# A change to a kernel

A Trainium2 kernel in Tile. Each change is traced through the code before it is run; then its result is given, and at the end why.

## The inputs

From the reference program:

~~~python
D_MODEL = 1024
BATCH = 1
SEQ = 1024
DEPTH = 1
DEC_BATCH = 8
DEC_SEQ = 1
PAST_LEN = 4096
PAGE_SIZE = 128
N_HEADS_A = 8
HEAD_DIM_A = 64
D_ATTN = N_HEADS_A * HEAD_DIM_A
DILATED_PATTERNS = ((128, 1), (512, 4), (2048, 16))
MAX_WINDOW = 2048
NUM_BUCKETS = 32
MAX_DISTANCE = 2048
N_HEADS_B = 16
HEAD_DIM_B = 64
D_INNER = N_HEADS_B * HEAD_DIM_B
N_SSM_GROUPS = 2
HEADS_PER_GROUP = N_HEADS_B // N_SSM_GROUPS
D_STATE = 128
CONV_WIDTH = 4
SSD_CHUNK = 128
D_XBC = D_INNER + 2 * N_SSM_GROUPS * D_STATE
D_MIX = D_ATTN + D_INNER
D_IN_PROJ = 3 * D_ATTN + D_INNER + D_XBC + N_HEADS_B
N_MEM = 256
N_HEADS_X = 4
HEAD_DIM_X = D_MODEL // N_HEADS_X
D_FF = ((8 * D_MODEL // 3 + 127) // 128) * 128
EPS = 1e-6
NEG_INF = -1e30
kernel_name = "hymba_dilated_ssd_macaron_step"
~~~

The reference program's inputs, by name, type and shape:

~~~text
x_prompt: float32 [1, 1024, 1024]
x_sample: float32 [8, 1, 1024]
cache_win_k: float32 [1, 8, 2048, 8, 64]
cache_win_v: float32 [1, 8, 2048, 8, 64]
cache_conv: float32 [1, 8, 3, 1536]
state_ssm: float32 [1, 8, 16, 64, 128]
cache_mem_k: float32 [1, 8, 256, 4, 256]
cache_mem_v: float32 [1, 8, 256, 4, 256]
mem_prompt: float32 [1, 256, 1024]
rel_bias: float32 [32, 8]
g_ffn1: float32 [1, 1024]
w1_gate: float32 [1, 1024, 2816]
w1_up: float32 [1, 1024, 2816]
w1_down: float32 [1, 2816, 1024]
g_mix: float32 [1, 1024]
w_in: float32 [1, 1024, 4112]
conv_w: float32 [1, 4, 1536]
conv_b: float32 [1, 1536]
dt_bias: float32 [1, 16]
a_log: float32 [1, 16]
d_skip: float32 [1, 16]
g_ssm: float32 [1, 1024]
w_out: float32 [1, 1536, 1024]
g_mem: float32 [1, 1024]
w_ck: float32 [1, 1024, 1024]
w_cv: float32 [1, 1024, 1024]
g_cross: float32 [1, 1024]
w_cq: float32 [1, 1024, 1024]
w_co: float32 [1, 1024, 1024]
g_ffn2: float32 [1, 1024]
w2_gate: float32 [1, 1024, 2816]
w2_up: float32 [1, 1024, 2816]
w2_down: float32 [1, 2816, 1024]
g_final: float32 [1024]
~~~

## The kernel

This version passes the check below. Parts that the changes do not touch are left out, as marked.

~~~python
import math
from contextlib import ExitStack, nullcontext
import numpy as np
import concourse.bass as bass
import concourse.tile as tile
from concourse import mybir
from concourse._compat import with_exitstack
F32 = mybir.dt.float32
F32R = mybir.dt.float32r
I32 = mybir.dt.int32
AF = mybir.ActivationFunctionType
OP = mybir.AluOpType
# ... lines 13 to 16 left out
T = SEQ + NDEC
DM = 1024
DFF = 2816
KD = DM // 128
EPS = 1e-6
NEG = -1e30
TGS = ((0, 344), (344, 344), (688, 344))
NTT = SEQ // 128
PA = 388
GR = ((0, PA), (PA, PA), (2 * PA, T - 2 * PA))
# ... lines 27 to 29 left out
FACTOR_ENG = "PPPPDDPPPPPPDP"
SQUARE_ENG = "DAAAAAADAAA"
WEIGHT_DVE = "0600075424654875"
ROWS = ("g_ffn1", "g_mix", "g_cross", "g_ffn2", "g_mem", "g_ssm", "conv_b", "conv_w", "g_final")
# ... lines 34 to 38 left out
def _shape_constants():
# ... lines 40 to 43 left out
    one = (np.arange(32)[:, None] == _bucket(d)[None]) & (c > 0)[None]
# ... lines 45 to 48 left out
    hot[:32] = np.concatenate([one, oned], 1)
    hot[32:, :RP] = lnc
    row = np.arange(128)
    heads = ((row % 8)[:, None] == (np.arange(512) // 64)[None]) & (row % 32 < 16)[:, None]
    tok = np.where(row % 32 < 16, row % 32 // 8 * 4 + row // 32, -1)
    tokens = np.stack([tok, row // 8], 1)[:, :, None] == np.arange(8)
# ... lines 55 to 58 left out
def tile_step(ctx, tc, a, o):
# ... lines 60 to 67 left out
    st = {}
    def phase(es, side="left", **pools):
        for key, bufs in pools.items():
            st["n"] = st.get("n", 0) + 1
            st[key] = es.enter_context(tc.tile_pool(name=f"{key}{st['n']}", bufs=bufs, side=side, reuse_waits="tile"))
# ... lines 73 to 75 left out
        tag, bufs = (("x1", 4), ("x1", 4), ("x2", 2), ("x3", 2))[k // 2]
# ... lines 77 to 83 left out
    sq_, acc_, g1_, u1_ = ring("tu", 4, PA), ring("ts", 3, PA), ring("tg", 2, PA), ring("tv", 2, 344)
    ip = sq_(128).bitcast(I32)
    nc.gpsimd.iota(ip, pattern=[[1, 128]], base=0, channel_multiplier=-1)
    ident = cp.tile([128, 128], F32, name="ident")
    nc.vector.tensor_scalar(ident, ip, 0.0, None, op0=OP.is_equal)
    triu = cp.tile([128, 128], F32, name="triu")
    nc.vector.tensor_scalar(triu, ip, 0.0, None, op0=OP.is_ge)
    one_d = cp.tile([128, 1], F32, name="one_d")
    nc.vector.memset(one_d, 1.0 / DM)
    one_g = cp.tile([128, 1], F32, name="one_g")
    nc.vector.memset(one_g, 1.0 / 512)
# ... lines 95 to 97 left out
    def PT(name="pt"):
        return pp.tile([128, 4, 128], F32, name=name, tag="t", bufs=2)
    def PO(name="po"):
        return pp.tile([128, 512], F32, name=name, tag="o", bufs=1)
    pair = ExitStack()
    def banks(shape, bufs):
        pair.close()
        st["n"] = st.get("n", 0) + 1
        st["pair"] = pair.enter_context(tc.tile_pool(name=f"pair{st['n']}", bufs=bufs, space=PSUM, reuse_waits="tile"))
        st["shape"], st["bufs"] = shape, bufs
# ... lines 108 to 110 left out
    banks((128, 512), 2)
    flat = lambda p: p.rearrange("p a b -> p (a b)")
    cols = {name: i * 8 for i, name in enumerate(ROWS[:6])}
    cols["g_final"] = 108
    vin = sq_(128)[:116]
    nc.scalar.dma_start(vin, a["rows"])
    gv = cp.tile([128, 116], F32, name="gv")
    pv = PT("pv")
    nc.tensor.transpose(pv[:, 0, :116], vin, ident[:116, :116])
# ... lines 120 to 123 left out
    def rstd(out, ms):
        pn, n = out.shape
        v, y, w = (cp.tile([128, 12], F32, name=nm, tag=nm, bufs=4)[:pn, :n] for nm in ("rs_v", "rs_y", "rs_w"))
        nc.vector.tensor_scalar(v, ms, EPS, None, op0=OP.add)
        nc.vector.tensor_scalar(w.bitcast(I32), v.bitcast(I32), 1, None, op0=OP.logical_shift_right)
        nc.vector.tensor_scalar(y.bitcast(I32), w.bitcast(I32), -1.0, float(0x5f3759df), op0=OP.mult, op1=OP.add)
        for i in range(3):
# ... lines 131 to 137 stand in the diff
        pf = flat(PT("prow"))
        for j in range(parts):
            q = min(j * w, n - w)
# ... lines 141 to 150 stand in the diff
    def norm(g, **kw):
        return {"g": g, "xh": [A(f"xh{k}") for k in range(KD)], "xl": [A(f"xl{k}") for k in range(KD)], **kw}
    def nstat(N, x, k, ti, eng=nc.gpsimd):
        t0, n = N["groups"][ti]
        s = slice(t0, t0 + n)
        acc = N["acc"][ti]
        q = N["sq"](n) if k else acc
        nc.scalar.activation(q, x[k][:, s], AF.Square)
# ... lines 159 to 165 stand in the diff
        nc.vector.scalar_tensor_tensor(l, x[k][:, s], g, h.bitcast(F32), op0=OP.mult, op1=OP.subtract)
    def wt(name, dt):
        return wp.tile([128, 1024], dt, name=name, tag="w", bufs=4)
    def wload(src, dve=0, dst=None):
        raw = wp.tile([128, 1040], F32, name="wr", tag="wr", bufs=2)
# ... lines 171 to 175 left out
        hi, lo = dst or (wt(nm, F32R) for nm in ("wh", "wl"))
        nc.scalar.copy(hi[:, :w], raw[:, :w])
# ... lines 178 to 192 left out
    P0, P1, R = (slice(t0, t0 + n) for t0, n in GR)
    NR = GR[2][1]
    MATS = ("B11", "B21", "B22", "T2", "T3", "T1", "T4")
    def pair_of(q, name, n):
        return tuple(q.tile([128, n], F32R, name=name + i) for i in "hl")
    def put(dst, src, eng):
        nc.scalar.copy(dst[0], src)
        eng.tensor_sub(dst[1], src, dst[0].bitcast(F32))
    def factors(es, side, F, names):
        phase(es, side, fr=1)
        for nm in names:
            n, w = (KD, NR) if nm == "R" else (KD // 2, PA)
            F[nm] = [pair_of(st["fr"], f"{nm}{k}", w) for k in range(n)]
# ... lines 206 to 232 stand in the diff
            normed(b, x, g, r, k, R)
            put(F["R"][k], b, nc.gpsimd if k % 2 else nc.vector)
    SUMS = {"S1": ("A21", "A22", OP.add), "S2": ("S1", "A11", OP.subtract), "S3": ("A11", "A21", OP.subtract),
            "S4": ("A12", "S2", OP.subtract)}
    def two(n):
        t = wt("fw", F32R)
        return t[:, :n], t[:, n:2 * n]
    def split(hl, src, like=lambda t: t):
        hi, lo = like(hl[0]), like(hl[1])
        st["turn"] = not st.get("turn")
        nc.scalar.copy(hi, src)
        (nc.vector if st["turn"] else nc.gpsimd).tensor_sub(lo, src, hi.bitcast(F32))
# ... lines 245 to 249 left out
    def three(ps, w, j, v, start, stop):
        js = slice(j * 128, (j + 1) * 128)
        for i, (l, m) in enumerate(((w[0], v[0]), (w[0], v[1]), (w[1], v[0]))):
            nc.tensor.matmul(ps, l[:, js], m, start=bool(start and not i), stop=bool(stop and i == 2), skip_group_check=True)
    ORDER = (("A11", 0, "B11", True), ("S2", 1, "T2", False), ("A12", 0, "B21", False), ("S3", 1, "T3", False),
# ... lines 255 to 261 stand in the diff
            if not m:
                return wt("fs", F32)
            if not held:
                held.append(rp.tile([128, T], F32, name="fs", tag="r"))
            return held[0]
        sets = [[PD("fb") for _ in range(3)] + [PO("fb")], [flat(PT("fb")) for _ in range(2)] + [PS("fb"), PS("fb")]]
        cut = lambda p: p[:, :2 * NR].rearrange("p (i t) -> p i t", t=NR)
        sets = [([p[:, :PA] for p in q[:3]], cut(q[3])) for q in sets]
        for bk, _ in sets:
            h = F["B11"][0][0]
            nc.tensor.matmul(bk[1], h[:, :128], h, start=True, stop=True, skip_group_check=True)
        def bank_set():
            st["set"] = not st.get("set")
            return sets[st["set"]]
# ... lines 276 to 280 left out
        def gate_up(m):
            q = m % 2
            g_, u_ = raw_(cols_of(wg, m * 128)), raw_(cols_of(wu, m * 128))
# ... lines 284 to 294 left out
            def rest(name, w):
                i = name in ("A21", "A22")
                first, last = name in ("A11", "A22"), name in ("A12", "A21")
                for j in range(4):
                    three(rb[:, int(i)], w, j, F["R"][j + (4 if name in ("A12", "A22") else 0)], first and j == 0, last and j == 3)
            def rest_end():
# ... lines 301 to 303 left out
                put(Hd["R"][q], hr, nc.vector)
            def evac(name):
                if name == "A11":
                    nc.scalar.copy(b2, b1)
                elif name == "S2":
                    e["U2"] = acc_(PA)
                    nc.scalar.copy(e["U2"], b2)
                elif name == "A12":
                    e["g0"] = g1_(PA)
                    nc.scalar.activation(e["g0"], b1, AF.Silu)
                elif name == "S3":
                    e["U3"] = acc_(PA)
                    nc.scalar.copy(e["U3"], b2)
                elif name == "S1":
                    e["u1"] = sq_(PA)
                    nc.vector.tensor_add(e["u1"], b3, e["U3"])
                elif name == "S4":
                    g1, u1 = g1_(PA), e["u1"]
# ... lines 322 to 324 left out
                    if Hd["plain"]:
                        put(Hd["B22" if q else "B12"], u1, nc.vector)
                    elif q:
                        b12, t1 = Hd["b"]
                        nc.vector.tensor_sub(t1, u1, t1)
                        put(Hd["T2"], t1, nc.vector)
                        put(Hd["B22"], u1, nc.gpsimd)
                        nc.vector.tensor_sub(b12, u1, b12)
                        put(Hd["T3"], b12, nc.gpsimd)
                elif name == "A22":
                    u0, u1 = sq_(PA), e["u1"]
                    nc.vector.scalar_tensor_tensor(u0, b2, 0.5, e["g0"], op0=OP.mult, op1=OP.mult)
                    put(Hd["B21" if q else "B11"], u0, nc.vector)
                    if Hd["plain"]:
                        pass
                    elif q:
                        t2 = Hd["b"][1]
                        nc.vector.tensor_sub(u0, u0, t2)
                        put(Hd["T4"], u0, nc.gpsimd)
                    else:
                        nc.vector.tensor_sub(u0, u1, u0)
                        put(Hd["T1"], u0, nc.gpsimd)
                        Hd["b"] = (u1, u0)
            late = m == 0
            early = {}
            for name, b, f, first in ORDER:
                if late and name == "A21":
# ... lines 352 to 354 left out
                w = early.pop(name, None) or mat(name)
                if f:
                    for j in range(4):
                        three(bk[b], w, j, F[f][j], first and j == 0, j == 3)
                if f:
                    evac(name)
# ... lines 361 to 366 stand in the diff
        def down(m0):
            ra, rb_ = (raw_(wd[m * 128:(m + 1) * 128]) for m in (m0, m0 + 1))
            sums = sums_of(1)
            twice = lambda t: t.rearrange("p (i c) -> p i c", i=2)
            for c in range(2):
# ... lines 372 to 379 left out
                def need(name):
# ... lines 381 to 384 left out
                    elif name in ("A12", "A22"):
                        pair(("A12", "A22"), wb)
                    else:
                        i = 0 if name in ("S1", "S2") else 2
                        for j, nm in enumerate((("S1", "S2"), ("S3", "S4"))[i // 2]):
                            add_up(nm, t, sums[:, (i + j) * 256:(i + j + 1) * 256])
                        pair(("S1", "S2") if i == 0 else ("S3", "S4"), sums[:, i * 256:(i + 2) * 256])
                U = []
                for u in range(2):
                    bk, r2 = bank_set()
                    U.append({"b": bk, "x": (x[2 * c + u], x[2 * c + u + 4]), "r": r2, "j": u})
                def evac(name, e):
                    b1, b2, b3 = e["b"]
                    xa, xb = e["x"]
                    add = nc.vector.tensor_add
                    if name == "A11":
                        nc.scalar.copy(b2, b1)
                    elif name == "S2":
                        add(xa[:, P1], xa[:, P1], b2)
                    elif name == "A12":
                        add(xa[:, P0], xa[:, P0], b1)
                    elif name == "S3":
                        add(xb[:, P1], xb[:, P1], b2)
                    elif name == "S1":
                        add(xb[:, P1], xb[:, P1], b3)
                    elif name == "S4":
                        add(xa[:, P1], xa[:, P1], b3)
                    elif name == "A22":
                        add(xb[:, P0], xb[:, P0], b2)
                def evac_r(name, e):
# ... lines 415 to 417 left out
                    elif name == "A22":
# ... lines 419 to 431 left out
        def down_last(m0):
            W = {}
            for i in range(2):
                t = raw_(wd[(m0 + i) * 128:(m0 + i + 1) * 128])
                for h, raw in enumerate((t[:, :512], t[:, 512:])):
                    W[i, h] = tuple(st["lw"].tile([128, 512], F32R, name=f"lw{j}", tag=f"lw{j}", bufs=4) for j in "hl")
                    put(W[i, h], raw, nc.gpsimd)
            for ti, (t0, n) in enumerate(GR):
                s = slice(t0, t0 + n)
                V = Hd["R"] if ti == 2 else (Hd[("B11", "B12")[ti]], Hd[("B21", "B22")[ti]])
                for b in range(KD):
# ... lines 443 to 445 left out
                    fin(b, ti)
        last = DFF // 128 - 2
        for m in range(0, DFF // 128, 2):
            for nm in MATS if m < last else ("B11", "B12", "B21", "B22"):
                Hd[nm] = tuple(hid(nm + i, F32R) for i in "hl")
            Hd["R"] = [tuple(st["fh"].tile([128, NR], F32R, name="hR" + i, tag="hR", bufs=4) for i in "hl") for _ in range(2)]
            Hd["plain"] = m == last
            for i in range(2):
                with nullcontext():
                    gate_up(m + i)
                if mid:
                    mid(m + i)
# ... lines 458 to 460 left out
            else:
                turn()
# ... lines 463 to 480 left out
    ph, pr_, sv, sx = ExitStack(), ExitStack(), ExitStack(), ExitStack()
    phase(sv, su=1)
    su = st["tp"] = st["su"]
    F = factors(pr_, "right", {}, MATS[:3] + ("R",))
    phase(sx, "right", sx=1)
    x = [X(k, f"x{k}") for k in range(KD)]
    r = rp.tile([128, T], F32, name="r", tag="r")
    msq, rc = (cp.tile([128, 11], F32, name=nm) for nm in ("msq", "rc"))
# ... lines 489 to 497 left out
    def w_next(i):
        if i < KD:
# ... lines 500 to 567 left out
    def x_in(t0, t1):
        s = slice(t0 * 128, min(t1 * 128, T))
        w = s.stop - s.start
        tiles = [(t, xin[t].shape[0], xin[t]) for t in range(t0, t1)]
        for k in range(KD):
            p = PO("px") if k % 3 == 1 else PS("px")
            for j, (t, n, xt) in enumerate(tiles):
                nc.tensor.transpose(p[:, j * 128:j * 128 + n], xt[:n, k * 128:(k + 1) * 128], ident[:n, :n])
            if k % 2:
                nc.scalar.copy(x[k][:, s], p[:, :w])
            else:
                nc.vector.tensor_copy(x[k][:, s], p[:, :w])
    def prep(k):
        ts = [sq_(PA) for _ in range(4)] if k % 2 else [acc_(PA), acc_(PA), acc_(PA), g1_(PA)]
        b11, b12, b21, b22 = ts
        for b, i, s in ((b11, k, P0), (b12, k, P1), (b21, k + 4, P0), (b22, k + 4, P1)):
            normed(b, x, "g_ffn1", r, i, s)
        eng = lambda i: nc.vector if FACTOR_ENG[i + 7 * (k % 2)] == "D" else nc.gpsimd
        put(F["B11"][k], b11, eng(0))
        put(F["B21"][k], b21, eng(1))
        nc.vector.tensor_sub(b11, b12, b11)
        put(F["B22"][k], b22, eng(2))
        nc.vector.tensor_sub(b12, b22, b12)
        nc.vector.tensor_sub(b22, b22, b11)
        put(F["T1"][k], b11, eng(3))
        put(F["T2"][k], b22, eng(4))
        nc.vector.tensor_sub(b21, b21, b22)
        put(F["T3"][k], b12, eng(5))
        put(F["T4"][k], b21, eng(6))
# ... lines 597 to 606 left out
    nc.vector.tensor_copy(relb[:, 8:].rearrange("k (b h) -> k b h", h=8), relb[:, None, :8].to_broadcast([40, 8, 8]))
    def bias_in(i):
# ... lines 609 to 612 left out
        def rest():
            p = flat(PT("prb"))
            nc.tensor.matmul(p[:nr, :n], wm, hot, start=True, stop=True)
            rb = stage()[:nr, :n]
            nc.scalar.copy(rb, p[:nr, :n])
# ... lines 618 to 621 left out
    for e in START:
# ... lines 623 to 625 left out
        elif e == "t":
            mem_t()
        elif e == "l":
# ... lines 629 to 631 left out
        elif e == "w":
            w_next(nw)
            nw += 1
        elif e == "h":
            bs.append(bias_in(nb))
            nb += 1
        elif e == "b":
            bs.pop(0)()
        elif e == "x":
            x_in(*groups.pop(0))
        elif e == "R":
            rows_in()
        elif e == "f":
            sx.close()
            factors(pr_, "right", F, MATS[3:])
        elif e == "k":
            mem_k(nk)
            nk += 1
        elif e == "v":
# ... lines 651 to 654 left out
        elif e in "0123":
            prep(int(e))
        elif e == "r":
            prep_r(F, x, "g_ffn1", r)
    taps_in()
    sv.close()
    phase(ph, fh=1)
    def mid1(m):
        if m == 3:
            with tc.issue_after(st["load"]):
                nc.sync.dma_start(o[10][0, :, 0:2], a["cache_conv"][0, :, 1:3])
        if m >= 4 and m % 2 == 0 and m < 20:
            h = m // 2 - 2
            with tc.issue_after(st["load"]):
                nc.sync.dma_start(u_scr[h], r_scr[h:h + 1].broadcast_to([128, RP]))
    mx0, lx = ExitStack(), ExitStack()
    M = {}
    def turn1():
        pr_.close()
        phase(mx0, "right", ap=1)
        phase(lx, lw=1)
        M.update(norm("g_mix", **stats(GR, sq_, g1_)))
    def fin1(b, ti):
        t0, n = GR[ti]
        nsplit(M, x, b, slice(t0, t0 + n))
        nstat(M, x, b, ti)
        if ti == 2:
            nc.sync.dma_start(x_scr[b * 128:(b + 1) * 128], x[b])
    ffn(x, F, a["w1_gate"][0], a["w1_up"][0], a["w1_down"][0], fin1, turn1, mid1)
    lx.close()
    ph.close()
    w_in = a["w_in"][0]
    mx = ExitStack()
    hx = ExitStack()
    phase(hx, hp=3)
    phase(mx, mp=1)
    mp = st["tp"] = st["mp"]
# ... lines 692 to 699 stand in the diff
            p = banks[ti] if banks else PD(name)
            dense(p[:, :n], [(blk(W, k), (N["xh"][k][:, s], N["xl"][k][:, s])) for k in range(KD)])
            evac(p[:, :n], s, n)
            if not ti:
                flush()
    r = M["r"]
    def qkv(hp):
        tag = "hb" if hp % 2 else "ha"
        q32, k32, v32 = (H(tag, nm)[:, :T] for nm in ("q32", "k32", "v32"))
# ... lines 709 to 713 left out
        pd8 = PT("pd8")
        for i, v in enumerate((q32, k32, v32)):
            nc.tensor.transpose(pd8[:8, i], v[:, SEQ:T], ident)
        for i, n in ((0, 2), (2, 1)):
            c8 = acc_()[:8, :n * 128]
            nc.vector.tensor_copy(c8, flat(pd8)[:8, i * 128:(i + n) * 128])
# ... lines 720 to 723 left out
    def conv_block(m):
# ... lines 725 to 729 left out
        def ev(p, s, n):
# ... lines 731 to 735 left out
            nc.scalar.copy(tail, raw[:, SEQ:SEQ + 11])
            cv = tq.tile([128, SEQ], F32, name="cv", tag="cv", bufs=1)
            nc.scalar.activation(cv, raw[:, 3:3 + SEQ], AF.Identity, scale=hw(3), bias=hv[:, gg, 0, mi:mi + 1])
            for i in range(3):
                nc.vector.scalar_tensor_tensor(cv, raw[:, i:i + SEQ], hw(i), cv, op0=OP.mult, op1=OP.add)
            th = raw[:, 3:3 + SEQ]
            nc.scalar.activation(th, cv, AF.Tanh)
            nc.vector.scalar_tensor_tensor(cv, th, 1.0, cv, op0=OP.add, op1=OP.mult)
            nc.sync.dma_start(xbc_scr[m * 128:(m + 1) * 128], cv)
            def rows():
                q = PD("pcv")
                nc.tensor.transpose(q[:11, :128], tail, ident)
                cvo = tq.tile([16, 128], F32, name="cvo", tag="cvo", bufs=1)[:11]
                nc.scalar.copy(cvo, q[:11, :128])
                nc.sync.dma_start(o[4][0, 0][:, m * 128:(m + 1) * 128], cvo[0:3])
                nc.sync.dma_start(o[10][0, :, 2, m * 128:(m + 1) * 128], cvo[3:11])
            late.append(rows)
        proj(M, W, ev, "pxbc")
    def z_block(m, tag=sq_):
        W = wload(cols_of(w_in, 1536 + m * 128))
        def ev(p, s, n):
# ... lines 757 to 759 left out
            nc.vector.scalar_tensor_tensor(th, th, 1.0, p, op0=OP.add, op1=OP.mult)
# ... lines 761 to 763 left out
    phase(pre, pq=1)
    pq = st["pq"]
    wdt = pq.tile([128, KD, 16], F32, name="wdt")
    nc.sync.dma_start(wdt, cols_of(w_in, 4096, 16))
    wdg = pq.tile([128, KD, 32], F32, name="wdg")
    nc.vector.memset(wdg, 0.0)
    for k in range(KD):
# ... lines 771 to 782 left out
    nc.vector.tensor_reduce(fold, ident.rearrange("p (i h) -> p h i", h=16), mybir.AxisListType.X, OP.add)
    for t0, n in TGS:
        s = slice(t0, t0 + n)
        p = PD("pdt")
        for k in range(KD):
# ... lines 788 to 790 left out
    pdt = flat(PT("pdtt"))
# ... lines 792 to 797 left out
    bc9 = lambda t: t[:, None, :].to_broadcast([128, 9, 16])
# ... lines 799 to 804 left out
    nc.vector.tensor_scalar(u_, e_, 2.0, None, op0=OP.add)
# ... lines 806 to 809 left out
    for m in range(17, 1, -2):
        nc.vector.scalar_tensor_tensor(w_, w_, 1.0 / m, u_, op0=OP.add, op1=OP.mult)
    nc.vector.scalar_tensor_tensor(w_, w_, 1.0, e_, op0=OP.add, op1=OP.mult)
    nc.vector.tensor_scalar(dtk, dtk, 0.0, None, op0=OP.max)
    nc.vector.scalar_tensor_tensor(dtk, w_, 2.0, dtk, op0=OP.mult, op1=OP.add)
# ... lines 815 to 818 left out
    pc = PT("pcs")
# ... lines 820 to 828 left out
    p = PT("pdd")
    nc.tensor.transpose(p[:32, 0, :8], dd, ident[:8, :8])
# ... lines 831 to 839 left out
    at = ExitStack()
    phase(at, tq=1)
    tq = st["tq"]
    SL = lambda name, bufs, dt=F32: tq.tile([128, 1024], dt, name=name, tag=name, bufs=bufs)
    def attention(hp, q32, k32, v32):
# ... lines 845 to 860 left out
        for e in range(2):
# ... lines 862 to 875 left out
            for b in range(NTT):
# ... lines 877 to 885 left out
                nm = tmp("nm", shape=(128, 1), bufs=4)
# ... lines 887 to 930 left out
    phase(sp_, sp=1)
# ... lines 932 to 986 left out
    p = PT("pgs")
    nc.tensor.transpose(p[:8, 0, :64], gs, ident[:64, :64])
# ... lines 989 to 1004 left out
    def pod_end():
# ... lines 1006 to 1009 left out
        p = PT("pod2")
# ... lines 1011 to 1026 left out
    b64 = lambda t, n=8: t[:, :, None].to_broadcast([128, n, 64])
    b128 = lambda t: t[:, None, :].to_broadcast([128, 8, 128])
    v8 = lambda t, n: t.rearrange("p (h n) -> p h n", n=n)
    def ssd(g, c):
# ... lines 1031 to 1048 left out
        p = PT("pcb")
        nc.tensor.matmul(p[:, 0], B[:, ck], C[:, ck], start=True, stop=True)
        nc.tensor.transpose(p[:, 1], B[:, ck], ident)
# ... lines 1052 to 1054 left out
        nc.scalar.copy(btk, p[:, 1])
# ... lines 1056 to 1058 left out
        p = PT("pxt")
        for j in range(4):
            nc.tensor.transpose(p[:, j], xc[4 * g + j][:, ck], ident)
        pst = PS("pst")
        xd = []
        for u in range(2):
            h4 = slice(g * 8 + u * 4, g * 8 + u * 4 + 4)
            xdt = g1_(256)
            nc.vector.tensor_mul(v8(xdt, 64), v8(flat(p)[:, u * 256:(u + 1) * 256], 64), b64(dtk[:, c, h4], 4))
# ... lines 1068 to 1070 left out
            xd.append(xdt)
        py = PO("py")
# ... lines 1073 to 1080 left out
        for j in range(4):
            m = 4 * g + j
            nc.vector.scalar_tensor_tensor(xc[m][:, ck], xc[m][:, ck], dsk[:, m:m + 1], py[:, j * 128:(j + 1) * 128],
                                           op0=OP.mult, op1=OP.add)
# ... lines 1085 to 1088 left out
        else:
            nc.scalar.copy(hn, pst)
        hst[g] = hn
    def state_out(g):
        p = PT("phs")
        for j in range(4):
            nc.tensor.transpose(p[:, j], hst[g][:, j * 128:(j + 1) * 128], ident)
        sg = sp.tile([128, 1024], F32, name="hsg", tag="E", bufs=2)[:, :512].rearrange("p (j n) -> p j n", n=128)
        nc.scalar.copy(sg, p)
        st["late"] = nc.sync.dma_start(o[5][0, 0, g * 8:g * 8 + 8].rearrange("(j e) p n -> (e p) j n", e=2), sg).ins
    def gate(g, ti):
# ... lines 1100 to 1102 left out
        for u in range(2):
            zt = (sp.tile([128, 1024], F32, name="zt", tag="E", bufs=2) if g and ti == 2 else H("ha", "zt"))[:, :2 * n].rearrange("p (j t) -> p j t", t=n)
            m = 4 * g + 2 * u
            nc.sync.dma_start(zt, z_scr[m * 128:(m + 2) * 128, s].rearrange("(j p) t -> p j t", p=128))
            for j in range(2):
                e = nc.vector if g and j else nc.gpsimd
                e.tensor_mul(xc[m + j][:, s], xc[m + j][:, s], zt[:, j])
                nc.scalar.activation(zt[:, j], xc[m + j][:, s], AF.Square)
            zs.append(zt)
# ... lines 1112 to 1118 stand in the diff
        for m in range(4 * g, 4 * g + 4):
            nc.scalar.activation(yh[m][:, s], xc[m][:, s], AF.Copy, scale=gain("g_ssm", m))
            nc.vector.scalar_tensor_tensor(yl[m][:, s], xc[m][:, s], gain("g_ssm", m), yh[m][:, s].bitcast(F32),
                                           op0=OP.mult, op1=OP.subtract)
    cct = mp.tile([128, 6, NDEC, 3], F32, name="cct")
# ... lines 1124 to 1126 left out
    def dec_conv(g):
# ... lines 1128 to 1131 left out
        pf = flat(PT("pcc"))
        for m in range(6):
            nc.tensor.transpose(pf[:, m * 24:(m + 1) * 24], cc_[:, m * 128:(m + 1) * 128], ident[:24, :24])
        nc.vector.tensor_copy(cct.rearrange("p m b i -> p (m b i)"), pf[:, :144])
        wb = lambda i: hv[:, g, i, :, None].to_broadcast([128, 6, NDEC])
# ... lines 1137 to 1143 left out
        nc.vector.scalar_tensor_tensor(xd, ct, 1.0, xd, op0=OP.add, op1=OP.mult)
        nc.vector.tensor_mul(dtx[g], xd[:, 0:4], ddb[:, 0, g * 4:g * 4 + 4])
        p = PT("pbc")
        for j in range(2):
            nc.tensor.transpose(p[:8, j], xd[:, 4 + j], ident)
        bcT = sq_()[:8, :256]
        nc.vector.tensor_copy(bcT, flat(p)[:8, :256])
        nc.sync.dma_start(bc_scr[g], bcT)
    def dec_ssm(g, b0):
        sv = H("hb", "sv")[:, :1024].rearrange("p (b j n) -> p b j n", b=2, n=128)
        hs = slice(g * 8, g * 8 + 8)
        for u in range(2):
            b = b0 + u
            nc.sync.dma_start(sv[:, u], a["state_ssm"][0, b, hs].rearrange("(j e) p n -> (e p) j n", e=2))
            bb = acc_()[:, :256]
# ... lines 1159 to 1164 left out
            nc.vector.tensor_mul(t1, sv[:, u], bb[:, None, 128:].to_broadcast([128, 4, 128]))
            nc.vector.tensor_reduce(yd[g][:, :, b], t1, mybir.AxisListType.X, OP.add)
            nc.sync.dma_start(o[11][0, b, hs].rearrange("(j e) p n -> (e p) j n", e=2), sv[:, u])
    def dec_out(g):
        nc.vector.tensor_mul(dtx[g], xcd[:, g, 0:4], dsk[:, g * 4:g * 4 + 4, None].to_broadcast([128, 4, NDEC]))
# ... lines 1170 to 1177 left out
    def wout_o(mp):
        for i, W in enumerate(w_out2(0, mp)):
            rows = slice((2 * mp + i) * 128, (2 * mp + i + 1) * 128)
            for t0, n in TGS:
                s = slice(t0, t0 + n)
                t_ = sq_()
# ... lines 1184 to 1188 left out
    def wout_a(mp):
        for i, W in enumerate(w_out2(1, mp)):
# ... lines 1191 to 1193 left out
            for t0, n in TGS:
# ... lines 1195 to 1197 left out
                t_ = sq_()
                nc.vector.tensor_mul(t_, p[:, :n], rg[0][:, s])
                nc.gpsimd.tensor_add(x[m][:, s], x[m][:, s], t_)
    yh, yl, rg = [None] * 8, [None] * 8, [None] * 2
# ... lines 1202 to 1220 left out
    rg[0] = sp.tile([128, T], F32, name="rg0", tag="bc4", bufs=4)
    big = lambda nm: sp.tile([128, T], F32R, name=nm, tag="bc4", bufs=4)
    rg[1] = big("rg1").bitcast(F32)
    gates = {0: (0, 0), 1: (0, 1), 2: (0, 2), 5: (1, 0), 7: (1, 1)}
    for c in range(NTT):
        ssd(1, c)
        flush()
# ... lines 1228 to 1233 left out
        if c == 1:
            oh, ol = [], []
            for k in range(4):
# ... lines 1237 to 1239 left out
                nc.scalar.copy(h_, ot)
                nc.vector.tensor_sub(l_, ot, h_.bitcast(F32))
                oh.append(h_)
                ol.append(l_)
        if c > 1 and c % 2:
            wout_o(c // 2 - 1)
        if c == 3:
            for m in range(4):
                yh[m], yl[m] = A(f"yh{m}"), A(f"yl{m}")
# ... lines 1249 to 1254 stand in the diff
    wout_o(3)
    for mp_ in range(2):
        wout_a(mp_)
    for m in range(4, 8):
        yh[m], yl[m] = (H(tag, nm, F32R)[:, :T] if m < 7 else big(nm) for nm, tag in (("yh", "ha"), ("yl", "hb")))
# ... lines 1260 to 1265 stand in the diff
        wout_a(mp_)
    N = norm("g_cross", **stats(TGS, acc_, sq_))
    for m in range(KD):
        W = wload(w_out[1024:].rearrange("(k p) n -> p k n", p=128)[:, :, m * 128:(m + 1) * 128])
        for ti, (t0, n) in enumerate(TGS):
# ... lines 1271 to 1273 left out
            t_ = sq_()
            nc.vector.tensor_mul(t_, p[:, :n], rg[1][:, s])
            nc.vector.tensor_add(x[m][:, s], x[m][:, s], t_)
            nstat(N, x, m, ti)
        nc.sync.dma_start(x2_scr[m * 128:(m + 1) * 128], x[m])
    for ti in range(3):
        for m in range(KD):
            nsplit(N, x, m, slice(TGS[ti][0], sum(TGS[ti])))
    sp_.close()
    mx.close()
    w_cq, w_co = a["w_cq"][0], a["w_co"][0]
    r = N["r"]
    cc = ExitStack()
    phase(cc, cq=1)
    cq = st["tp"] = st["cq"]
    banks((128, 512), 1)
    acts = [None] * KD
# ... lines 1291 to 1294 left out
    nc.vector.tensor_reduce(fold, ident.rearrange("p (g j) -> p j g", j=32)[:, :8], mybir.AxisListType.X, OP.add)
    def cross_q(h):
        q32[h] = [H(tag, "q32")[:, :T] for tag in ("ha", "hb")]
        cqd = cq.tile([8, 256], F32, name="cqd", tag="cqd", bufs=2)
        for d in range(2):
# ... lines 1300 to 1303 left out
            proj(N, W, ev, "pcq", [PS("pcq"), st["pair"].tile([128, 512], F32, name="pcq", tag="q", bufs=1), PO("pcq")] if h + 1 == d else None)
            def rows(d=d, q=q):
                p8 = PD("pq8")
                nc.tensor.transpose(p8[:8, :128], q[:, SEQ:T], ident)
# ... lines 1308 to 1310 left out
            late.append(rows)
        if h == 3:
            flush()
    def cross_dec(h):
# ... lines 1315 to 1319 left out
        for b0 in (0, 4):
            qb = cq.tile([128, 4, 256], F32, name="cqb", tag="cqb", bufs=1)
            nc.sync.dma_start(qb, bass.AP(tensor=cq_scr.tensor, offset=cq_scr[h, b0].offset, ap=[[0, 128], [1, 1024]]))
            for mt in range(2):
                kt = cached(a["cache_mem_k"], b0, mt)
                for b in range(4):
                    nc.vector.tensor_tensor_reduce(kt[:, b], kt[:, b], qb[:, b], 1.0, 0.0, OP.mult, OP.add,
                                                   sc[:, mt, b0 + b:b0 + b + 1])
        p = st["pair"].tile([128, 4, 128], F32, name="pcs2", tag="q", bufs=1)
        for mt in range(2):
            nc.tensor.transpose(p[:8, mt], sc[:, mt], ident)
        S8 = cq.tile([8, 256], F32, name="S8", tag="S8", bufs=1)
        nm8 = tmp("nm8", shape=(8, 2), bufs=2)
        pf = flat(p)[:8, :256]
        nc.vector.tensor_reduce(nm8[:, 0:1], pf, mybir.AxisListType.X, OP.max)
        nc.vector.tensor_scalar(nm8[:, 0:1], nm8[:, 0:1], -1.0, None, op0=OP.mult)
        nc.scalar.activation(S8, pf, AF.Exp, bias=nm8[:, 0:1], accum_out=nm8[:, 1:2])
# ... lines 1337 to 1339 left out
        for mt in range(2):
            nc.tensor.transpose(p[:, mt, :8], S8[:, mt * 128:(mt + 1) * 128], ident[:8, :8])
# ... lines 1342 to 1344 left out
        pof = flat(st["pair"].tile([128, 4, 128], F32, name="cpod", tag="q", bufs=1))
# ... lines 1346 to 1360 left out
        else:
            for d in range(2):
                h_, l_ = (t[:, SEQ:T] for t in acts[2 * h + d])
                nc.scalar.copy(h_, p[:, d, :8])
                nc.vector.tensor_sub(l_, p[:, d, :8], h_.bitcast(F32))
    def cross_att(h):
# ... lines 1367 to 1371 left out
        for src in (mkr, mvr):
            hh = cq.tile([128, 2, 256], F32R, name="mh", tag="mh", bufs=4)
            ll = cq.tile([128, 2, 256], F32R, name="ml", tag="mh", bufs=4)
            nc.scalar.copy(hh, src)
            nc.vector.tensor_sub(ll, src, hh.bitcast(F32))
            hl_.append((hh, ll))
        (mkh, mkl), (mvh, mvl) = hl_
        for hf in range(2):
            qh, ql = (cq.tile([128, 2, 512], F32R, name=nm, tag="qs", bufs=2) for nm in ("qh", "ql"))
            cs = slice(hf * 512, (hf + 1) * 512)
            for d in range(2):
                nc.scalar.copy(qh[:, d], q32[h][d][:, cs])
                nc.vector.tensor_sub(ql[:, d], q32[h][d][:, cs], qh[:, d].bitcast(F32))
            pr = X(4, "cpr")[:, :1024].rearrange("p (j m) -> p j m", m=256)
            for tt in range(2):
# ... lines 1387 to 1394 left out
                nm = tmp("cnm", shape=(128, 2), bufs=4)
                nc.vector.tensor_reduce(nm, ps, mybir.AxisListType.X, OP.max)
                nc.vector.tensor_scalar(nm, nm, -1.0, None, op0=OP.mult)
                sm = tmp("csm", shape=(128, 2), bufs=4)
                for u in range(2):
                    nc.scalar.activation(pr[:, tt * 2 + u], ps[:, u], AF.Exp, bias=nm[:, u:u + 1], accum_out=sm[:, u:u + 1])
# ... lines 1401 to 1405 left out
            for mt in range(2):
                p = PT("pct")
                for j in range(4):
                    nc.tensor.transpose(p[:, j], pr[:, j, mt * 128:(mt + 1) * 128], ident)
                nc.scalar.copy(th[:, mt], flat(p))
                nc.vector.tensor_sub(tl[:, mt], flat(p), th[:, mt].bitcast(F32))
            for d in range(2):
# ... lines 1413 to 1419 left out
                if h < 2:
                    og = cq.tile([128, 512], F32, name="cog", tag="cog", bufs=2)
                    nc.scalar.copy(og, po)
                    row = h * 256 + d * 128
                    nc.sync.dma_start(co_scr[row:row + 128, cs], og)
                else:
                    h_, l_ = (t[:, cs] for t in acts[2 * h + d])
                    nc.scalar.copy(h_, po)
                    nc.vector.tensor_sub(l_, po, h_.bitcast(F32))
    def cross_in(k):
# ... lines 1430 to 1432 left out
        nc.scalar.copy(h_, ot)
# ... lines 1434 to 1441 left out
    cross_q(3)
    for k in range(4):
        cross_in(k)
    acts[4:] = [(A("coh"), A("col")) for _ in range(4)]
    cross_dec(2)
# ... lines 1447 to 1462 stand in the diff
        for t0, n in TGS:
            s = slice(t0, t0 + n)
# ... lines 1465 to 1470 stand in the diff
        for m in range(KD):
            if not ti:
                t = A("cw")
                W[m] = wload(wco(1, m), dst=(t[:, :512], t[:, 512:1024]))
# ... lines 1475 to 1488 stand in the diff
        pl.close()
        pr_.close()
        phase(yx, "right", lw=1)
        st["tp"] = st["lw"]
        st["sqs"] = st["lw"].tile([128, T], F32, name="fsq")
    def fin2(b, ti):
        t0, n = GR[ti]
        s = slice(t0, t0 + n)
        acc = st["sqs"][:, s]
        q = st["lw"].tile([128, PA], F32, name="fq", tag="fq", bufs=3)[:, :n] if b else acc
        nc.scalar.activation(q, x[b][:, s], AF.Square)
        if b:
            (nc.vector if ti == 2 else nc.gpsimd).tensor_add(acc, acc, q)
        nc.scalar.activation(x[b][:, s], x[b][:, s], AF.Copy, scale=gain("g_final", b))
        if b == KD - 1:
# ... lines 1504 to 1510 left out
    def final_rstd(ti):
        pf = PO("pfs")
        for j, (t, tk) in enumerate(blocks(ti)):
            nc.tensor.matmul(pf[:tk.stop - tk.start, j:j + 1], st["sqs"][:, tk], one_d, start=True, stop=True)
        f = tmp("fr", shape=(128, 4), bufs=3)
        full = 3 if ti < 2 else 2
        rstd(f[:, :full], pf[:, :full])
        if full < 3:
            rstd(f[:NDEC, 2:3], pf[:NDEC, 2:3])
        return f
    def emit(ti):
        for j, (t, tk) in enumerate(blocks(ti)):
# ... lines 1523 to 1526 left out
            elif j % 2:
                ps = [flat(PT("pfn")) for _ in range(2)]
            else:
                ps = [PS("pf") for _ in range(2)]
            for k in range(KD):
                nc.tensor.transpose(ps[k // 4][:w, k % 4 * 128:k % 4 * 128 + 128], x[k][:, tk], ident)
# ... lines 1533 to 1539 stand in the diff
        'mem_prompt', 'rel_bias', 'g_ffn1', 'w1_gate', 'w1_up', 'w1_down', 'g_mix', 'w_in', 'conv_w', 'conv_b',
        'dt_bias', 'a_log', 'd_skip', 'g_ssm', 'w_out', 'g_mem', 'w_ck', 'w_cv', 'g_cross', 'w_cq', 'w_co', 'g_ffn2',
        'w2_gate', 'w2_up', 'w2_down', 'g_final']
_OUTS = [((1, 1024, 1024), 'float32'), ((8, 1, 1024), 'float32'), ((1, 1, 1024, 8, 64), 'float32'),
         ((1, 1, 1024, 8, 64), 'float32'), ((1, 1, 3, 1536), 'float32'), ((1, 1, 16, 64, 128), 'float32'),
         ((1, 1, 256, 4, 256), 'float32'), ((1, 1, 256, 4, 256), 'float32'), ((1, 8, 1, 8, 64), 'float32'),
         ((1, 8, 1, 8, 64), 'float32'), ((1, 8, 3, 1536), 'float32'), ((1, 8, 16, 64, 128), 'float32')]
def kernel(**inputs):
# ... lines 1548 to 1552 left out
    given["rows"] = np.concatenate([np.asarray(given.pop(name)).reshape(-1, 128) for name in ROWS])
# ... lines 1554 to 1559 left out
    for i, (shape, dtype) in enumerate(_OUTS):
        outs.append(nc.dram_tensor(f"out_{i}_dram", shape, mybir.dt.from_np(np.dtype(dtype)), kind="ExternalOutput").ap())
# ... lines 1562 to 1565 left out
~~~

## The check

Each version is built for the chip and then run in the instruction-level simulator with its race detector on. The run must end, and the outputs must be finite and agree with the reference within bounds. A version can fail by a data race, a semaphore race, a deadlock, NaN or inf, wrong values, a read of memory that it has not written, or a refusal by the build. The simulator fills memory that was never written with NaN and refuses most reads of bytes that still belong to an earlier tile. Tile gives a tile its slot at its first write; tiles of one tag take their slots in the order in which the code first writes them, while other ready work may be reordered; a deadlock over slots is found when the kernel is built.

## Change 1, to the kernel above

~~~diff
--- before.py
+++ after.py
@@ -131,7 +131,7 @@
             nc.vector.scalar_tensor_tensor(w, y, -0.5, y, op0=OP.mult, op1=OP.mult)
             nc.vector.tensor_mul(w, w, v)
             nc.vector.scalar_tensor_tensor(out if i == 2 else y, w, 1.5, y, op0=OP.add, op1=OP.mult)
-    def rstd_row(acc, one):
+    def rstd_start(acc, one):
         n = acc.shape[1]
         parts = -(-n // 128)
         w = -(-n // parts)
@@ -141,10 +141,15 @@
             nc.tensor.matmul(pf[:w, 500 + j:501 + j], acc[:, q:q + w], one, start=True, stop=True)
         c = cp.tile([128, 4], F32, name="rs_c", tag="rs_c", bufs=4)
         rstd(c[:w, :parts], pf[:w, 500:500 + parts])
-        for j in range(parts):
-            q = min(j * w, n - w)
-            nc.tensor.transpose(pf[:, q:q + w], c[:w, j:j + 1].to_broadcast([w, 128]), ident[:w, :w])
-        return pf[:, :n]
+        def finish(pf=None):
+            pf = flat(PT("prow")) if pf is None else pf
+            for j in range(parts):
+                q = min(j * w, n - w)
+                nc.tensor.transpose(pf[:, q:q + w], c[:w, j:j + 1].to_broadcast([w, 128]), ident[:w, :w])
+            return pf[:, :n]
+        return finish
+    def rstd_row(acc, one):
+        return rstd_start(acc, one)()
     def stats(groups, acc, sq):
         return {"groups": groups, "acc": [acc(n) for _, n in groups], "sq": sq,
                 "r": rp.tile([128, T], F32, name="r", tag="r")}
@@ -159,7 +164,10 @@
         if k:
             N["add", ti] = (nc.vector if k == KD - 1 else eng).tensor_add(acc, acc, q).ins
         if k == KD - 1:
-            nc.scalar.copy(N["r"][:, s], rstd_row(acc, one_d))
+            row = rstd_start(acc, one_d)
+            N["row", ti] = lambda *bank: nc.scalar.copy(N["r"][:, s], row(*bank))
+            if not N.get("later"):
+                N["row", ti]()
     def nsplit(N, x, k, s):
         g, h, l = gain(N["g"], k), N["xh"][k][:, s], N["xl"][k][:, s]
         nc.scalar.activation(h, x[k][:, s], AF.Copy, scale=g)
@@ -206,27 +214,6 @@
         return F
     def normed(out, x, g, r, k, s):
         nc.vector.scalar_tensor_tensor(out, x[k][:, s], gain(g, k), r[:, s], op0=OP.mult, op1=OP.mult)
-    def prep_p0(F, x, g, r):
-        F["b"] = []
-        for k in range(KD):
-            b = hid("pb")
-            normed(b, x, g, r, k, P0)
-            put(F["B11" if k < 4 else "B21"][k % 4], b, nc.gpsimd if k % 2 else nc.vector)
-            F["b"].append(b)
-    def prep_p1(F, x, g, r):
-        for k in range(KD // 2):
-            b11, b21, b12, b22 = F["b"][k], F["b"][k + 4], hid("pb"), hid("pb")
-            normed(b12, x, g, r, k, P1)
-            nc.gpsimd.tensor_sub(b11, b12, b11)
-            normed(b22, x, g, r, k + 4, P1)
-            put(F["B22"][k], b22, nc.gpsimd)
-            nc.vector.tensor_sub(b12, b22, b12)
-            nc.vector.tensor_sub(b22, b22, b11)
-            put(F["T1"][k], b11, nc.gpsimd)
-            put(F["T2"][k], b22, nc.vector)
-            nc.vector.tensor_sub(b21, b21, b22)
-            put(F["T3"][k], b12, nc.vector)
-            put(F["T4"][k], b21, nc.gpsimd)
     def prep_r(F, x, g, r):
         for k in range(KD):
             b = u1_(NR)
@@ -255,7 +242,7 @@
              ("S1", 2, "T1", True), ("S4", 2, "B22", False), ("A22", 1, "T4", False), ("A21", None, None, False))
     def hid(name, dt=F32):
         return st["fh"].tile([128, PA], dt, name=name, tag="hP", bufs=14)
-    def ffn(x, F, wg, wu, wd, fin, turn, mid=None):
+    def ffn(x, F, wg, wu, wd, fin, turn, mid=None, rest_in=None):
         Hd = {}
         held = []
         def sums_of(m):
@@ -361,6 +348,8 @@
                 if name[0] == "A" and not late:
                     rest(name, w)
             if late:
+                if rest_in:
+                    rest_in(sets[not st["set"]][0][2])
                 for name in ("A11", "A12", "A22", "A21"):
                     rest(name, mat(name))
             rest_end()
@@ -692,8 +681,9 @@
     pre = ExitStack()
     late = []
     def flush():
-        while late:
-            late.pop()()
+        todo, late[:] = late[:], []
+        while todo:
+            todo.pop()()
     def proj(N, W, evac, name="pj", banks=None):
         for ti, (t0, n) in enumerate(TGS):
             s = slice(t0, t0 + n)
@@ -1112,7 +1102,10 @@
         nc.gpsimd.tensor_add(zs[0], zs[0], zs[1])
         acc = zs[0][:, 0]
         nc.gpsimd.tensor_add(acc, acc, zs[0][:, 1])
-        late.append(lambda: nc.scalar.copy(rg[g][:, s], rstd_row(acc, one_g)))
+        def begin():
+            row = rstd_start(acc, one_g)
+            late.append(lambda: nc.scalar.copy(rg[g][:, s], row()))
+        late.append(begin)
     def gate_split(g, ti):
         t0, n = TGS[ti]
         s = slice(t0, t0 + n)
@@ -1249,6 +1242,7 @@
             for ti in range(3):
                 gate_split(0, ti)
     flush()
+    flush()
     dec_out(1)
     state_out(1)
     x = [None] * KD
@@ -1260,6 +1254,7 @@
     for ti in range(3):
         if ti == 2:
             gate(1, ti)
+            flush()
             flush()
         gate_split(1, ti)
     for mp_ in range(2, 4):
@@ -1447,16 +1442,9 @@
     cross_att(2)
     cross_dec(3)
     cross_att(3)
-    banks((128, 512), 2)
-    cc.close()
-    hx.close()
-    ph, pl, pr_ = ExitStack(), ExitStack(), ExitStack()
-    phase(ph, fh=1)
-    F = factors(pl, "left", {}, MATS[:3])
+    wco = lambda half, m: w_co[half * 512:half * 512 + 512].rearrange("(k p) n -> p k n", p=128)[:, :, m * 128:(m + 1) * 128]
     x = [None] * KD
-    N = stats(GR, acc_, sq_)
-    wco = lambda half, m: w_co[half * 512:half * 512 + 512].rearrange("(k p) n -> p k n", p=128)[:, :, m * 128:(m + 1) * 128]
-    for m in range(KD):
+    def wco_a(m):
         x[m] = X(m, f"x{m}")
         nc.sync.dma_start(x[m], x2_scr[m * 128:(m + 1) * 128])
         W = wload(wco(0, m))
@@ -1465,6 +1453,34 @@
             p = PD("pco")
             dense(p[:, :n], [(blk(W, k), (acts[k][0][:, s], acts[k][1][:, s])) for k in range(4)])
             nc.vector.tensor_add(x[m][:, s], x[m][:, s], p[:, :n])
+    for m in range(4):
+        wco_a(m)
+    banks((128, 512), 2)
+    cc.close()
+    hx.close()
+    ph, pl, pr_ = ExitStack(), ExitStack(), ExitStack()
+    phase(ph, fh=1)
+    F = factors(pl, "left", {}, MATS[:3])
+    N = stats(GR, acc_, sq_)
+    for m in range(4, KD):
+        wco_a(m)
+    N["later"] = True
+    F["v"] = {}
+    def prep_p0(k):
+        b = F["v"]["B21" if k >= 4 else "T1", k % 4] = hid("pb")
+        normed(b, x, "g_ffn2", N["r"], k, P0)
+        put(F["B11" if k < 4 else "B21"][k % 4], b, nc.gpsimd if k % 2 else nc.vector)
+    def prep_p1(k):
+        v = F["v"]
+        b11, b21, b12, b22 = v["T1", k], v["B21", k], *((hid("pb"), hid("pb")) if k < 3 else (g1_(PA), g1_(PA)))
+        normed(b12, x, "g_ffn2", N["r"], k, P1)
+        normed(b22, x, "g_ffn2", N["r"], k + 4, P1)
+        nc.vector.tensor_sub(b11, b12, b11)
+        put(F["B22"][k], b22, nc.gpsimd)
+        nc.vector.tensor_sub(b12, b22, b12)
+        nc.vector.tensor_sub(b22, b22, b11)
+        nc.gpsimd.tensor_sub(b21, b21, b22)
+        v["T2", k], v["T3", k], v["T4", k] = b22, b12, b21
     W = {}
     for ti, (t0, n) in enumerate(GR):
         s = slice(t0, t0 + n)
@@ -1475,14 +1491,26 @@
             p = PD("pco")
             dense(p[:, :n], [(blk(W[m], k), (acts[4 + k][0][:, s], acts[4 + k][1][:, s])) for k in range(4)])
             nc.vector.tensor_add(x[m][:, s], x[m][:, s], p[:, :n])
-            nstat(N, x, m, ti, nc.vector if ti else nc.gpsimd)
+            nstat(N, x, m, ti)
+            if ti and not m:
+                N["row", ti - 1]()
+            if ti == 1 and m:
+                prep_p0(m - 1)
+            if ti == 2 and m:
+                if m == 1:
+                    prep_p0(KD - 1)
+                elif m % 2:
+                    prep_p1(m // 2 - 1)
+    prep_p1(3)
     mx0.close()
     r = N["r"]
     factors(pr_, "right", F, ("R",) + MATS[3:])
-    with tc.issue_after(N["add", 1]):
-        prep_p0(F, x, "g_ffn2", r)
-    prep_p1(F, x, "g_ffn2", r)
-    prep_r(F, x, "g_ffn2", r)
+    for nm, eng in (("T2", nc.vector), ("T1", nc.gpsimd), ("T3", nc.vector), ("T4", nc.gpsimd)):
+        for k in range(KD // 2):
+            put(F[nm][k], F["v"][nm, k], eng)
+    def rest2(bank):
+        N["row", 2](bank)
+        prep_r(F, x, "g_ffn2", r)
     yx = ExitStack()
     fr = {}
     def turn2():
@@ -1533,7 +1561,7 @@
             nc.vector.tensor_scalar(yt[:w, :512], ps[0][:w], fr[ti][:w, j:j + 1], None, op0=OP.mult)
             nc.scalar.activation(yt[:w, 512:], ps[1][:w], AF.Copy, scale=fr[ti][:w, j:j + 1])
             nc.sync.dma_start(o[0][0, tk] if t < NTT else o[1][:, 0], yt[:w])
-    ffn(x, F, a["w2_gate"][0], a["w2_up"][0], a["w2_down"][0], fin2, turn2)
+    ffn(x, F, a["w2_gate"][0], a["w2_up"][0], a["w2_down"][0], fin2, turn2, rest_in=rest2)
     yx.close()
     ph.close()
 _INS = ['x_prompt', 'x_sample', 'cache_win_k', 'cache_win_v', 'cache_conv', 'state_ssm', 'cache_mem_k', 'cache_mem_v',
~~~

### Trace

1. The hunks in order.
 - `rstd_row` splits into `rstd_start` (statistics in a PSUM tag "t" tile, `rs_c`) and `finish` (transposes into a second "t" tile or a bank handed in).
 - `nstat` stores `N["row", ti]` and runs it at once unless `N["later"]` is set.
 - The old `prep_p0`/`prep_p1` go.
 - `ffn` gains `rest_in`, called with `sets[not st["set"]][0][2]`.
 - `flush` takes a snapshot of `late`.
 - `gate` appends `begin`, which appends the row copy. Two extra `flush()` calls are added.
 - `wco_a` runs for m 0..3 before `banks((128, 512), 2)` and the closes of `cc` and `hx`.
 - New `prep_p0(k)`/`prep_p1(k)` interleave with the last `w_co` loop. T1..T4 are put after `mx0.close()`.
 - `rest2` is passed to the second `ffn`.

2. `rstd_start` for GR sizes. T = 1032, so the groups are 388, 388 and 256. For 388: parts = 4, w = 97, q = 0, 97, 194, 291. For 256: parts = 2, w = 128, q = 0, 128. The statistics go to columns 500..503, are read by `rstd` into `c`, and the first PT then has no further reader. `finish` takes a fresh PT, so the two are never needed together by one row, and tag "t" has two slots. `n`, `w`, `parts` and `c` are locals of one call, so each `finish` has its own values. The transposes have the same operand shapes as before.

3. Does `fin1`, which calls `nstat` inside `ffn`, now starve for a PT, since `sets` takes both "t" slots? It already asked for one "prow" there, which needs at least one of those slots free again. With one slot free, the first prow is released after `rstd` reads it and the second can follow. No cycle arises.

4. `nstat` closure: `row`, `s` and `N` are bound per call, so no loop variable leaks. For `norm` dictionaries "later" is absent and the row runs at once. `lambda *bank` passes nothing or one AP; `finish(pf=None)` accepts both.

5. `flush` and `gate`, with `gates = {0: (0, 0), 1: (0, 1), 2: (0, 2), 5: (1, 0), 7: (1, 1)}`. The gate call itself is left out, but `flush()` follows `ssd(1, c)` and precedes that region. Assuming it follows, a gate at c = 0 gives `begin` at c = 1 and the row copy at c = 2. At c = 2 todo holds [copy 0, begin 1] and pops begin first; both use separate "t" tiles in turn. (0, 2) begins at c = 3 and finishes at c = 4. (1, 0) begins at 6 and finishes at 7. (1, 1) begins in the first `flush()` after the loop and finishes in the second. The (1, 2) gate gets its own pair.
 Who reads `rg` early? `gate_split` scales by `gain`, not `rg`. `rg[0]` is read in `wout_a`, after the loop's two flushes. `rg[1]` is read after all of them.

6. Tag "bc4": are first writes still in an order that fits four slots? `rg[0]` is first written at c = 2, `rg[1]` at c = 7, and `yh[7]`/`yl[7]` in `gate_split(1, 0)` afterwards. The relative order is the old one. `acc` (in `zt`) is read only in `begin`, at the same flush as before, so its slot is held no longer.

7. `wco_a` for m 0..3. `X(m)` for k 0..3 lies in tag "x1" with four slots; `X(4, "cpr")` in `cross_att` lies in "x2", so the two do not meet. X is callable during the cross phase, so its pool does not wait for `cc` to close. `acts[0..3]` come from `cross_in`, written before. `PD` is already used in this bank configuration by `cross_q`'s `rows`; outputs are [:, :344] of (128, 512). The matmul results are consumed by `tensor_add` before `pair` closes. The name `x` is reset before the function is called and no later line resets it.

8. The last `w_co` loop, by hand. ti = 0: m = 7 starts row 0. ti = 1, m = 0: `N["row", 0]()` writes r[:, P0]. m = 1..7 run `prep_p0(0..6)`, reading x[k][:, P0], finished in ti = 0. m = 7 starts row 1. ti = 2, m = 0: row 1 goes to r[:, P1]. m = 1: `prep_p0(7)`. m = 3, 5, 7: `prep_p1(0, 1, 2)`, and `prep_p1(3)` after. Each reads x[k] and x[k+4] in P1, finished in ti = 1. No key is read early: `v["B21", k]` for k = 0..3 comes from `prep_p0(4..7)`, the last at m = 1, before the first `prep_p1`. The row 2 copy stays pending.

9. Slots of "hP" (14): eight from `prep_p0`, two each for k = 0, 1, 2 makes 14. k = 3 takes `g1_(PA)` twice, ring "tg" with 2 slots. `stats(GR, acc_, sq_)` holds the three "ts" slots and uses "tu" for squares, so "tg" is free. All are read by the T puts before `ffn` asks for 14 new "hP" tiles (7 MATS times 2) or `g1_` in `evac`. The wait on the puts needs only `factors(pr_, ...)`, which follows `mx0.close()`; no put waits on a later `hid`.

10. Arithmetic. `b11` = B12−B11 (T1), `b12` = B22−B12 (T3), `b22` = B22−T1 (T2), `b21` = B21−T2 (T4). The B22 put is written before `b22` is overwritten, and Tile orders the read before the write. The stored keys T2, T3, T4 = b22, b12, b21 match the removed puts. GpSimd operands here are SBUF only, as the Trainium skill's PSUM page requires.

11. `rest_in` in `gate_up(0)`. At m = 0 `late` is true, and `rest` for all four names comes after `rest_in`, so `F["R"]` is written first by `prep_r`. It reads r[:, R], written by the row 2 copy just before, and x[:, R], unchanged until `down`. `evac` writes neither.
 The bank: `sets[...][0][2]` is p[:, :388], and columns 0..255 fit. With one `bank_set` per gate_up (its call is left out), this is the idle set; only its index 1 was warmed. The transposes are read by ScalarE, and the next product there is S1 with first = True, so the bits are cleared. If it were the busy set, Tile's dependencies would still order the accesses.
 The PT tiles all being in `sets`, no new "t" tile is requested; row 2's statistics PT was read before `ffn`.

12. Tag "r" in `rp`: could `held` ("fs", tag "r") wait for N["r"], now read inside `ffn`? `if not m: return wt("fs", F32)` gives m = 0 another tile. `held` is first written at m = 1, after `prep_r`. That closes. `u1_(NR)` needs 256 of 344, with two slots, each released by its put. `rs_c` has four slots and only a row or two pending.

13. Forecast: nothing found fails. The riskiest new access is `rest2` reading r and writing `F["R"]` inside `gate_up(0)`. The order "`rest_in` before `rest(name, mat(name))`", together with the `if not m` branch, closes it. The remaining doubt lies in the left-out lines around `gate`, `bank_set` and PD. A pass is expected.

Verdict before the run: it passes the check (chance of passing: 85 in 100).

### Result

The version passed the check.

## Why change 1 passed

A near version deadlocked:

~~~text
DeadlockException: Deadlock detected!
Tile prow_20126 (needed by I-20127, InstMatmult from kernel.py::148) is waiting for a slot of tag 't' of pool 'psum' (bufs=2); all of that tag's slots are held by fb_19968, fb_19969.
Tile fw_20233 (needed by I-20234, InstTensorCopy from kernel.py::230) is waiting for a slot of tag 'w' of pool 'weights' (bufs=4); all of that tag's slots are held by fw_20162, fw_20177, fw_20192, fw_20207.
Tile fraw_20427 (needed by I-20428, InstDMACopy from kernel.py::235) is waiting for a slot of tag 'wr' of pool 'weights' (bufs=2); all of that tag's slots are held by fraw_20228, fraw_20230.
[cut]
~~~

From that version to this one:

~~~diff
--- before.py
+++ after.py
@@ -142,6 +142,6 @@
         c = cp.tile([128, 4], F32, name="rs_c", tag="rs_c", bufs=4)
         rstd(c[:w, :parts], pf[:w, 500:500 + parts])
-        def finish():
-            pf = flat(PT("prow"))
+        def finish(pf=None):
+            pf = flat(PT("prow")) if pf is None else pf
             for j in range(parts):
                 q = min(j * w, n - w)
@@ -166,5 +166,5 @@
         if k == KD - 1:
             row = rstd_start(acc, one_d)
-            N["row", ti] = lambda: nc.scalar.copy(N["r"][:, s], row())
+            N["row", ti] = lambda *bank: nc.scalar.copy(N["r"][:, s], row(*bank))
             if not N.get("later"):
                 N["row", ti]()
@@ -350,5 +350,5 @@
             if late:
                 if rest_in:
-                    rest_in()
+                    rest_in(sets[not st["set"]][0][2])
                 for name in ("A11", "A12", "A22", "A21"):
                     rest(name, mat(name))
@@ -1509,6 +1509,6 @@
         for k in range(KD // 2):
             put(F[nm][k], F["v"][nm, k], eng)
-    def rest2():
-        N["row", 2]()
+    def rest2(bank):
+        N["row", 2](bank)
         prep_r(F, x, "g_ffn2", r)
     yx = ExitStack()
~~~

The weakest place is row 2. `N["later"]` keeps it pending until `rest_in` runs inside `gate_up(0)`, when the two `flat(PT("fb"))` tiles of `sets` already hold both slots of `bufs=2` tag "t", which they get at their first writes and not at the `sets = [[PD("fb") ...` line. Later `gate_up` and `down` trips still take banks through `bank_set`, so those slots cannot be released first.

The near version's `finish()` always ran `flat(PT("prow"))`. Its message says exactly this: prow_20126, needed by I-20127 (`InstMatmult`; likely the first transpose of the row), waits for tag 't', held by fb_19968 and fb_19969. The matmuls that would end their use come after `prep_r`, which needs that row. The waits of fw_20233 and fraw_20427 in the weights pool are likely downstream.

The passing lines are `pf = flat(PT("prow")) if pf is None else pf` and `rest_in(sets[not st["set"]][0][2])`. The row borrows 256 of the 388 columns of a `PD("fb")` bank of `sets`, so no new "t" slot is asked for. The next product there, `("S1", 2, "T1", True)`, starts its group afresh. `rest_in` also precedes every `rest(name, mat(name))`, so `F["R"]` is written before it is read.

The deciding rule, that a tile waits while its tag's slots are all held, comes from the message and the code.

The trace in hindsight. The forecast was right. Step 11 decided it: it saw that all PT tiles are in `sets`, that no new "t" tile is requested, and that row 2's statistics tile was read before `ffn`. Step 12 closed the "r" slot through `if not m`.

Recounted: 4 × 97 = 388; 8 + 2 × 3 = 14 "hP" tiles; 7 × 2 = 14 afterwards; `prep_p1` at m = 3, 5, 7 gives 0, 1, 2.

Step 3 inferred a freed "t" slot for `fin1` from the earlier code, with lines of `down_last` left out. Step 5 assumed the place of the `gate` call, and step 11 that of `bank_set`. The pass settles these for the checker; a chip run is not run.

To carry over. When a deferred step is moved into a region that holds every slot of a PSUM tag, check whether it allocates that tag there. If it borrows a held bank instead, check that the bank's next use starts a new group.
